# A change to a kernel

A Trainium2 kernel in raw Bass. Each change is traced through the code before it is run; then its result is given, and at the end why.

## The inputs

From the reference program:

~~~python
D_MODEL = 1024
BATCH = 1
SEQ = 256
DEPTH = 1
D_MIX = D_MODEL
ATTN_HEAD_DIM = 64
ATTN_HEADS = (D_MIX // 2) // ATTN_HEAD_DIM
ATTN_KV_HEADS = 2
ATTN_WIDTH = ATTN_HEADS * ATTN_HEAD_DIM
ATTN_KV_WIDTH = ATTN_KV_HEADS * ATTN_HEAD_DIM
WINDOW = 128
BLOCK = 128
ROPE_THETA = 10000.0
GLA_HEADS = 4
GLA_WIDTH = D_MIX - ATTN_WIDTH
GLA_DV = GLA_WIDTH // GLA_HEADS
GLA_DK = GLA_DV // 2
GLA_QK_WIDTH = GLA_HEADS * GLA_DK
GLA_GATE_RANK = 16
GLA_GATE_TAU = 16.0
GLA_CHUNK = 64
D_FF = 2816
PLE_DIM = 256
EPS = 1e-6
IN_SIZES = (ATTN_WIDTH, ATTN_KV_WIDTH, ATTN_KV_WIDTH,
            GLA_QK_WIDTH, GLA_QK_WIDTH, GLA_WIDTH, GLA_GATE_RANK, GLA_WIDTH)
D_IN = sum(IN_SIZES)
DEPTH_2 = 2
N_AB_LAYERS = (DEPTH_2 + 1) // 2
N_C_LAYERS = DEPTH_2 // 2
M_HEADS = 4
M_QK_DIM = 64
M_V_DIM = 128
M_CHUNK = 64
GATE_SOFTCAP = 15.0
G_HEADS = 4
G_K_DIM = 128
G_V_DIM = 128
G_CHUNK = 64
SHORT_CONV = 4
C_HEADS = 8
C_K_DIM = D_MODEL // C_HEADS
C_V_DIM = D_MODEL // C_HEADS
C_CHUNK = 32
def setup_inputs(seed=0):
    out = dict(first_inputs(seed))
    for name, value in second_inputs(seed + 1).items():
        if name != "x":
            out[name + "_2"] = value
    return out
def setup_inputs(seed=0):
    import zlib
    import numpy as np
    out = dict(_drawn_inputs(seed))
    spreads = {}
    factors = {'q_norm': 6.104,
     'k_norm': 5.215,
     'attn_sinks': 31.34,
     'ple_gate_norm': 3.801,
     'ffn_conv_b_2': 2.739}
    for name, (base, spread) in spreads.items():
        noise = np.random.default_rng([zlib.crc32(name.encode()), seed]).standard_normal(out[name].shape)
        drawn = base * np.exp(spread * noise) if base else spread * noise
        out[name] = __import__('jax').numpy.asarray(drawn.astype(out[name].dtype))
    for name, factor in factors.items():
        out[name] = (out[name] * factor).astype(out[name].dtype)
    return out
~~~

## The kernel

This version passes the check below. Parts that the changes do not touch are left out, as marked.

~~~python
from contextlib import ExitStack
import numpy as np
import concourse.bass as bass
from concourse import mybir
F32 = mybir.dt.float32
F32R = mybir.dt.float32r
U32 = mybir.dt.uint32
ALU = mybir.AluOpType
ACT = mybir.ActivationFunctionType
AX_X = mybir.AxisListType.X
P = 128
SEQ = 256
NT = SEQ // P
D = 1024
KC = D // P
F = 2816
FC = F // P
GROUP = 256
GROUPS = F // GROUP
BANK = 512
# ... lines 21 to 23 left out
EPS = 1e-6
# ... lines 25 to 30 left out
def shape_constants():
    j = np.arange(P)[:, None]
    i = np.arange(P)[None, :]
    parts = {"ident": (j == i), "upper": (j <= i)}
# ... lines 35 to 57 left out
    def did(self, engine, name):
        assert name not in self.made, name
        self.count[engine] = self.count.get(engine, 0) + 1
        self.made[name] = (f"{engine}_done", self.count[engine])
        return self.sem(f"{engine}_done"), 1
    def after(self, name):
        if self.numbered is None:
            return self.sem("pe_done"), 1
        s, n = self.numbered[name]
        return self.sem(s), n
def build(nc, A, out, numbered, stop=None):
    const_at, _ = shape_constants()
    ctx = ExitStack()
    with ctx:
        steps = Steps(nc, ctx, numbered)
        after = steps.after
# ... lines 74 to 80 left out
        xh = sb("xh", [P, KC, SEQ], F32R)
        xl = sb("xl", [P, KC, SEQ], F32R)
        hidh = sb("hidh", [P, 2, 2, SEQ], F32R)
        hidl = sb("hidl", [P, 2, 2, SEQ], F32R)
# ... lines 85 to 90 left out
        psum = ctx.enter_context(nc.psum_tensor("psum", [P, 8, BANK], F32))
        class Columns:
            def __init__(self, tile):
                self.tile, self.n = tile, 0
            def take(self, n, parts=P):
                a = self.tile[0:parts, self.n:self.n + n]
                self.n += n
                assert self.n <= self.tile.shape[1], self.n
                return a
        few = Columns(small)
        def bank(b, a=0, n=BANK):
            return psum[:, b, a:a + n]
# ... lines 103 to 108 left out
        nrm = arena[:, 11776:13824].rearrange("p (t d) -> p t d", t=NT)
        emb = arena[:, 0:2048].rearrange("p (t d) -> p t d", t=NT)
        sgm = arena[:, 2048:4096].rearrange("p (t d) -> p t d", t=NT)
# ... lines 112 to 114 left out
        lo_done = sem("lo_done")
        used = sem("used")
# ... lines 117 to 119 left out
        hid_lo = sem("hid_lo")
# ... lines 121 to 123 left out
        params = sem("params")
        x_in = [sem(f"x_in{t}") for t in range(NT)]
        ident_in = sem("ident_in")
# ... lines 127 to 140 stand in the diff
            gain_at[name] = (n, counts[n % 2])
        def pool_gain(pool, name):
            n, _ = gain_at[name]
            if n >= 2:
                pool.wait_ge(*after(GAINS[n - 2][2]))
            at = 0
            for v in GAINS[n][1]:
# ... lines 148 to 160 left out
        FFN = SWIGLU + CONVFF
        first_slot, total_slots = {}, 0
        for part, slots in PARTS:
            first_slot[part] = total_slots
            total_slots += slots
        def sp_slot(sp, s, i, shape, parts):
            if not (isinstance(i, int) and s + RING * i < RING):
                sp.wait_ge(lo_done, 2 * (s - RING) + 2 + 2 * RING * i)
# ... lines 169 to 173 left out
        def sp_gate_up(sp, s, i, n, g):
            wg, wu, _ = FFN[n]
# ... lines 176 to 204 left out
        def split_hi(act, p, shape=(4, 512), i=0):
# ... lines 206 to 209 left out
            r, hi, _ = piece_of(p, shape)
            nc.scalar.activation(hi, r, ACT.Copy).then_inc(hi_done, 1)
        def split_lo(dve, p, shape=(4, 512), i=0):
            dve.wait_ge(hi_done, p + 1 + 2 * RING * i)
            r, hi, lo = piece_of(p, shape)
            nc.vector.tensor_tensor(lo, r, hi.bitcast(F32), ALU.subtract).then_inc(lo_done, 1)
        def weights(p, a, b):
            return (whi[:, p % RING, 0:a * b].rearrange("p (a b) -> p a b", a=a),
                    wlo[:, p % RING, 0:a * b].rearrange("p (a b) -> p a b", a=a))
        def three(pe_out, sh, sl, mh, ml, start, stop):
            nc.tensor.matmul(pe_out, sh, mh, start=start, stop=False, skip_group_check=True)
            nc.tensor.matmul(pe_out, sh, ml, start=False, stop=False, skip_group_check=True)
            return nc.tensor.matmul(pe_out, sl, mh, start=False, stop=stop, skip_group_check=True)
        def pe_turn(pe, X, t, b, to, tile, ready):
            pe.wait_ge(*after(ready))
            for c in range(4):
                last = nc.tensor.transpose(bank(to, c * P, P), tile[:, t, b * BANK + c * P:b * BANK + c * P + P], ident)
            last.then_inc(*steps.did("pe", f"{X}.T{t}{b}"))
# ... lines 228 to 230 left out
        def act_turn(act, X, t, b, at):
            src, hi, _ = turned(t, b, at)
            act.wait_ge(*after(f"{X}.T{t}{b}"))
            nc.scalar.activation(hi, src, ACT.Copy).then_inc(*steps.did("act", f"{X}.xh{t}{b}"))
        def dve_turn(dve, X, t, b, at):
            src, hi, lo = turned(t, b, at)
            dve.wait_ge(*after(f"{X}.xh{t}{b}"))
            nc.vector.tensor_tensor(lo, src, hi.bitcast(F32), ALU.subtract).then_inc(*steps.did("dve", f"{X}.xl{t}{b}"))
        half_power = few.take(64)
        def pool_rstd(pool, name, total, n, count, scratch):
            nc.gpsimd.tensor_scalar(scratch, total, 1.0 / count, EPS, ALU.mult, ALU.add)\
                .then_inc(*steps.did("pool", f"{name}.mean"))
            pool.wait_ge(*after(f"{name}.mean"))
            nc.gpsimd.tensor_tensor(scratch, scratch, half_power[:, 0:n], ALU.pow)\
                .then_inc(*steps.did("pool", name))
        ADD = {"ffn0": 0.5, "mix0o": 1.0, "ffn1": 0.5}
        POST = {"abo": "abp", "ffn2": "ffn2p", "hgo": "hgp", "ffn3": "ffn3p"}
# ... lines 248 to 256 stand in the diff
        def product_ready(prev, t, b):
            if (t, b) == (1, 1):
# ... lines 259 to 326 stand in the diff
                nc.vector.tensor_tensor(cut(nrm, t, b), bank(2 * t + b), g[:, b * BANK:b * BANK + BANK], ALU.mult)\
                    .then_inc(*steps.did("dve", f"{prev}.p{t}{b}"))
# ... lines 329 to 404 stand in the diff
        def pe_piece(pe, p, hi, lo, start, i=0, tile=None):
            pe.wait_ge(lo_done, p + 1 + 2 * RING * i)
            wh, wl = weights(p, 1, D)
            for t, b in BANKS:
                if tile in (None, t):
                    tok, col = slice(t * P, t * P + P), slice(b * BANK, b * BANK + BANK)
# ... lines 411 to 428 stand in the diff
                wait_turned(pe, part, 0)
# ... lines 430 to 436 stand in the diff
        def pe_unit(pe, p, rows=(), columns=(), shape=(4, 512), which=(0, 1, 2, 3), tile=None):
            for k in which:
                pe.wait_ge(lo_done, p + k + 1)
                wh, wl = weights(p + k, shape[0] // 2, shape[1])
                for kk in range(2):
                    kc = 2 * k + kk
                    for c0, c1, outs, starts in rows:
                        for t in range(NT) if tile is None else (tile,):
                            tok = slice(t * P, t * P + P)
                            last = three(outs[t], xh[:, kc, tok], xl[:, kc, tok], wh[:, kk, c0:c1], wl[:, kk, c0:c1],
# ... lines 447 to 450 left out
                if tile != 0:
                    last.then_inc(used, 1)
# ... lines 453 to 455 left out
        def splits(split, eng, p, shape=(4, 512), which=(0, 1, 2, 3)):
            for k in which:
                split(eng, p + k, shape)
        def pe_gate_up(pe, n, g, q, p, i):
            if not isinstance(g, int) or n * GROUPS + g >= 2:
                pe.wait_ge(hid_lo, g + n * GROUPS - 1)
            for k in range(4):
                if isinstance(g, int) and g == 0 and k % 2 == 0:
                    wait_turned(pe, f"ffn{n}", k // 2)
                pe.wait_ge(lo_done, p + k + 1 + 2 * RING * i)
                wh, wl = weights(p + k, 2, 512)
                for kk in range(2):
                    kc = 2 * k + kk
                    for c in range(2):
                        for j in range(2):
                            col = slice(256 * j + 128 * c, 256 * j + 128 * c + 128)
# ... lines 472 to 474 left out
                last.then_inc(used, 1)
        def pe_down(pe, n, g, q, p, i):
            pe.wait_ge(hid_lo, g + n * GROUPS + 1)
            for c in range(2):
                pe_piece(pe, p + c, hidh[:, q, c, :], hidl[:, q, c, :], False, i)
        def pe_ffn(pe, n):
# ... lines 481 to 484 left out
            for b in range(4):
                nc.tensor.matmul(bank(b), zero_r[:, :], xh[:, 0:2, :], start=True, stop=True, skip_group_check=True)
            def body(i):
                for half in range(2):
                    q = p + 4 + 6 * half
                    pe_gate_up(pe, n, i * 2 + half + 1, (half + 1) % 2, q, i)
                    pe_down(pe, n, i * 2 + half, half, q + 4, i)
            ffn_loop(pe, body)
# ... lines 493 to 504 stand in the diff
            G0 = n * GROUPS
            first = isinstance(g, int) and g == 0
            act.wait_ge(used, p + 2 * RING * i - (0 if first else 2))
# ... lines 508 to 516 left out
            act.wait_ge(conv_all, g + (G0 - 2 * GROUPS) + 1)
# ... lines 518 to 520 left out
        def dve_hidden(dve, n, g, q, i):
# ... lines 522 to 527 left out
            dve.wait_ge(conv_mid, g + (G0 - 2 * GROUPS) + 1)
            for k, done in ((1, conv_one), (0, conv_all)):
                if k == 0:
                    dve.wait_ge(conv_one, g + (G0 - 2 * GROUPS) + 1)
# ... lines 532 to 549 left out
        def act_ffn(act, n, following):
            p = 2 * first_slot[f"ffn{n}"]
            def body(i):
                for half in range(2):
                    q, g = p + 4 + 6 * half, i * 2 + half
                    early = 4 if isinstance(g, int) and g == 0 else 2
# ... lines 556 to 575 left out
            tail_splits(13)
            act_hid_hi(act, n, g, 0, b + 16, 0)
# ... lines 578 to 584 stand in the diff
                for half in range(2):
                    q, g = p + 4 + 6 * half, i * 2 + half
                    early = 4 if isinstance(g, int) and g == 0 else 2
                    for k in range(early):
                        split_lo(dve, q + k, i=i)
                    dve_hidden(dve, n, g, half, i)
                    for k in range(early, 4):
# ... lines 592 to 607 left out
            tail_splits(13)
            dve_hid_lo(dve, n, g, 0)
# ... lines 610 to 616 stand in the diff
            if st in ("ple", "ab"):
                first_pieces(split, eng, st, (4, 5))
        def first_pieces(split, eng, st, which):
            for k in which if st in stages else ():
                if st in ("ple", "ab"):
                    first, shape = (2 * first_slot["emb"], (2, D)) if st == "ple" else (2 * first_slot["ab"], (8, 16))
                    split(eng, first + k, shape if k < 2 else (4, 512) if st == "ab" else (2, D))
                else:
                    split(eng, 2 * first_slot[st] + k)
# ... lines 626 to 692 left out
        def dve_a_sums(dve):
            sq = sqa.rearrange("p (t n) -> p t n", t=NT)
            ss = a_ss.rearrange("p (t k) -> p t k", t=NT)
# ... lines 696 to 698 left out
        def dve_a_rows(dve):
# ... lines 700 to 716 left out
            for name, n, out_, heads in (("k", kn, kr, 2), ("q", qn, qr, 8)):
# ... lines 718 to 721 left out
                lo, hi = slice(0, 32), slice(32, 64)
# ... lines 723 to 927 left out
        def dve_level_l(dve, X, n, half, q, k, e, l, ready=()):
# ... lines 929 to 1106 left out
        def dve_mix0(dve):
# ... lines 1108 to 1139 left out
            for t in range(NT):
                dve_turn(dve, "mix0o", t, 1, 6 + t)
            out_splits(split_lo, dve, "mix0o", (7,))
            first_pieces(split_lo, dve, "ffn1", (0, 1))
        def pe_turn_p(pe):
            for c in range(2):
                for t in range(NT):
                    last = nc.tensor.transpose(bank(6, c * 256 + t * P, P), p_rows[:, t, c * P:c * P + P], ident)
# ... lines 1148 to 1158 stand in the diff
            p = 2 * first_slot["emb"]
            for c in range(2):
                pe.wait_ge(lo_done, p + c + 1)
# ... lines 1162 to 1168 stand in the diff
            pe_out_last(pe, "ple")
        def made(t):
            return psum[:, 4 + 2 * t:6 + 2 * t, :]
        def act_ple(act):
            total = emb_sums[0]
            act.wait_ge(used, 2 * first_slot["ple"])
            for t in range(NT):
                nc.scalar.activation(rows(sgm[:, t, :]), made(t), ACT.Square, accum_out=total[:, t:t + 1])\
# ... lines 1177 to 1183 stand in the diff
            for t in range(NT):
                pool.wait_ge(*after(f"emb.ss{t}"))
                pool_rstd(pool, f"emb.r{t}", total[:, t:t + 1], 1, D, r[:, t:t + 1])
        def dve_ple(dve):
            _, r = emb_sums
            g = gain_of(dve, "emb")
            for t in range(NT):
                dve.wait_ge(*after(f"emb.r{t}"))
# ... lines 1192 to 1198 stand in the diff
        Y = {"dk": arena[:, 0:1024], "dq": arena[:, 1024:2048], "dv": arena[:, 2048:3072], "mqk": arena[:, 8192:9216]}
        krow, qrow, vb = arena[:, 3072:4096], arena[:, 4096:5120], arena[:, 5120:6144]
        kb, kbT, kT2, qT2 = arena[:, 6144:7168], arena[:, 7168:8192], arena[:, 0:1024], arena[:, 1024:2048]
# ... lines 1202 to 1223 left out
        def pe_conv_unit(pe, name, ready=()):
# ... lines 1225 to 1228 left out
        def act_conv_first(act, name):
            act.wait_ge(used, ab_p[name] + 4)
            b = conv_banks(name)
            for c in range(4):
                last = nc.scalar.activation(Y[name][:, c * 256:c * 256 + 256], bank(b[c // 2], (c % 2) * 256, 256), ACT.Identity,
                                            scale=conv_tap(name, 3, c))
            last.then_inc(*steps.did("act", f"{name}.c3"))
        def dve_conv_rest(dve, name):
            b = conv_banks(name)
            for k in (2, 1, 0):
                dve.wait_ge(*after(f"{name}.c{k + 1}"))
                lag = 3 - k
                for c in range(4):
                    y = Y[name][:, c * 256 + lag:c * 256 + 256]
                    last = nc.vector.scalar_tensor_tensor(y, bank(b[c // 2], (c % 2) * 256, 256 - lag), conv_tap(name, k, c), y,
                                                          ALU.mult, ALU.add)
                last.then_inc(*steps.did("dve", f"{name}.c{k}"))
        def act_conv_silu(act, name):
            act.wait_ge(*after(f"{name}.c0"))
# ... lines 1248 to 1254 stand in the diff
                        for kk in range(4):
                            kc = 4 * m + kk
                            tok = slice(t * P, t * P + P)
                            last = three(bank(7, t * 16, 16), xh[:, kc, tok], xl[:, kc, tok], wh[:, kk, :], wl[:, kk, :],
                                         start=(kc == 0 and t == 0), stop=(kc == KC - 1))
                        if t == 1:
                            last.then_inc(used, 1)
                pe_unit(pe, ab_p["mv"], rows=[(0, 512, [bank(0), bank(1)], (True, True))], which=(k,), tile=t)
            pe_between(pe, "ab", piece)
            pe_conv_unit(pe, "mqk")
        def dve_gates(dve):
            dve.wait_ge(used, ab_p["small"] + 2)
            z, src = by_t(gz), bank(7, 0, 32).rearrange("p (t n) -> p t n", t=NT)
            b = spread["ab_m_gate_bias_2"].unsqueeze(1).broadcast_to([P, NT, 8])
            nc.vector.tensor_tensor(z[:, :, 0:8], src[:, :, 0:8], b, ALU.add).then_inc(*steps.did("dve", "gate.if"))
            dt = spread["ab_g_dt_bias_2"].unsqueeze(1).broadcast_to([P, NT, 4])
            nc.vector.tensor_tensor(z[:, :, 8:12], src[:, :, 8:12], dt, ALU.add).then_inc(*steps.did("dve", "gate.a"))
            nc.vector.tensor_copy(z[:, :, 12:16], src[:, :, 12:16]).then_inc(*steps.did("dve", "gate.b"))
        def act_gates(act):
            act.wait_ge(*after("gate.b"))
            nc.scalar.activation(by_t(gth), by_t(gz)[:, :, 0:8], ACT.Tanh, scale=1.0 / 15.0).then_inc(*steps.did("act", "gate.th"))
# ... lines 1276 to 1279 left out
            nc.scalar.activation(e[:, :, 4:8], e[:, :, 4:8], ACT.Exp, scale=-1.0).then_inc(*steps.did("act", "gate.ea"))
            nc.scalar.activation(e[:, :, 0:4], by_t(gcap)[:, :, 4:8], ACT.Exp, scale=-1.0).then_inc(*steps.did("act", "gate.ef"))
# ... lines 1282 to 1768 left out
        h_at, h_cross = (arena[:, 9216:10240], hq[0]), arena[:, 10240:10752]
        h_sil = (arena[:, 10752:11776], hk[0])
# ... lines 1771 to 1777 stand in the diff
        H_BANK = {0: 0, 1: 4, 2: 2, 3: 6, 4: 2, 5: 6, 6: 6, 7: 2}
        LEVEL_BANK = (0, 4)
        O_BANK = (2, 6)
        LEVEL_ORDER = [8, 0, 1, 2, 3, 4, 5, 6, 7]
        LEAD = 2
        AFTER = [1, 1, 1, 2, 1, 2, 1, 1, 2, 1, 1, 1, 2, 1, 2, 2, 0, 0]
        H_STEPS = [(u, n) for u in range(2) for n in LEVEL_ORDER]
        def pieces_after(g):
            first = LEAD + sum(AFTER[:g])
# ... lines 1787 to 1789 left out
        def dve_bounds(dve):
            nc.vector.tensor_tensor(lb_d, lb_logits[:, 8:16], lb_logits[:, 0:8], ALU.subtract).then_inc(*steps.did("dve", "lb.d"))
        def act_bounds(act):
            act.wait_ge(*after("lb.d"))
            nc.scalar.activation(lb, lb_d, ACT.Sigmoid).then_inc(*steps.did("act", "lb.s"))
            nc.scalar.activation(rest, lb_d, ACT.Sigmoid, scale=-1.0).then_inc(*steps.did("act", "lb.rest"))
# ... lines 1796 to 1798 left out
        def act_h_forget(act, u):
            act.wait_ge(used, hu(HF[u]) + 4)
            f = wide2(H_BANK[HF[u]])
            nc.scalar.activation(hb[u], f, ACT.Sigmoid).then_inc(*steps.did("act", f"hf{u}.s"))
            nc.scalar.activation(hk[u], f, ACT.Sigmoid, scale=-1.0).then_inc(*steps.did("act", f"hf{u}.k"))
# ... lines 1804 to 1806 left out
            for x in range(4):
                t = slice(x * SEQ, x * SEQ + SEQ)
                col = slice(4 * u + x, 4 * u + x + 1)
# ... lines 1810 to 1892 left out
        def dve_h_exponents(dve, m):
            u, n = divmod(m, 8)
            ready = [f"hb{u}{x}" for x in range(4)] + ([f"h{(m - 2) // 8}.l{(m - 2) % 8}"] if m >= 2 else [])
            dve_level_x(dve, f"h{u}", n, ALL_LEVELS[n], hb[u], h_e[u][n % 2], ready)
        def dve_h_decayed(dve, m):
            u, n = divmod(m, 8)
            if m >= 2:
                v, k = divmod(m - 2, 8)
                ready = [f"h{v}.P{k}"]
            else:
                ready = []
# ... lines 1904 to 1917 left out
        def act_h_square(act, u):
            act.wait_ge(*after(f"h{u}.O"))
            b = O_BANK[u]
            nc.scalar.activation(by_t(h_sq[u]), psum[:, b:b + 2, :], ACT.Square).then_inc(*steps.did("act", f"ho{u}.sq"))
        def act_h_rstd(act, u):
            act.wait_ge(*after(f"ho{u}.ss"))
            nc.scalar.activation(h_r[u], h_ss[u], ACT.Ln, scale=1.0 / P, bias=eps_col).then_inc(*steps.did("act", f"ho{u}.lr"))
            act.wait_ge(*after(f"ho{u}.lr"))
            nc.scalar.activation(h_r[u], h_r[u], ACT.Exp, scale=-0.5).then_inc(*steps.did("act", f"ho{u}.r"))
        def dve_h_sums(dve, u):
            dve.wait_ge(*after(f"ho{u}.sq"))
            nc.vector.tensor_reduce(h_ss[u], h_sq[u].rearrange("p (k d) -> p k d", d=P), AX_X, ALU.add).then_inc(*steps.did("dve", f"ho{u}.ss"))
        def dve_h_out_gain(dve, u):
# ... lines 1931 to 1933 left out
            nc.vector.tensor_tensor(mix[:, :, 512 * u:512 * u + 512], psum[:, b:b + 2, :],
                                    g[:, 512 * u:512 * u + 512].unsqueeze(1).broadcast_to([P, NT, 512]), ALU.mult)\
                .then_inc(*steps.did("dve", "hg.last" if u else "ho0.g"))
        def dve_h_out_gate(dve, u, t):
            dve.wait_ge(*after("hg.last" if u else "ho0.g"))
# ... lines 1939 to 1942 left out
                last = nc.vector.scalar_tensor_tensor(m, m, h_r[u][:, 4 * t + x:4 * t + x + 1], tok_head(h_sil[u])(t, x),
                                                      ALU.mult, ALU.mult)
# ... lines 1945 to 1952 stand in the diff
                    pe.wait_ge(*after("hs1"))
                    for t in range(NT):
                        pe_turn(pe, "hgo", t, 0, 6 + t, mix, f"hgo.m0{t}")
# ... lines 1956 to 2084 left out
        def pool_params(pool):
# ... lines 2086 to 2102 left out
            for dst, src in loads:
                pool.dma_start(dst, src).then_inc(params, 16)
# ... lines 2105 to 2121 left out
                at += n
            last.then_inc(*steps.did("dve", "params"))
        STAGES = ["ffn0", "mix0", "ffn1", "ple", "ab", "ffn2", "hg", "ffn3"]
# ... lines 2125 to 2131 stand in the diff
        def _(sp):
            sp.dma_start(h[:, 0, :], A["x"][0, 0:P, :]).then_inc(x_in[0], 16)
            for st in stages:
                if st.startswith("ffn"):
                    sp_ffn(sp, int(st[3]))
                elif st == "mix0":
                    sp_mix0(sp)
                else:
                    for part in {"ple": ("emb", "ple"), "ab": ("ab", "abo"), "hg": ("hg", "hgo")}[st]:
# ... lines 2141 to 2143 left out
            for t, b in BANKS:
                sp.wait_ge(*after(f"{last}.h{t}{b}"))
                sp.dma_start(cut(o, t, b), cut(h, t, b)).then_inc(out_sem, 16)
            sp.wait_ge(out_sem, 64)
        @block.gpsimd
        def _(pool):
            nc.gpsimd.memset(half_power, -0.5).then_inc(*steps.did("pool", "half_power"))
            gains = iter([g[0] for g in GAINS])
            next_gain(pool, gains)
            pool.wait_ge(*after("half_power"))
            for prev, st in steps_of:
# ... lines 2155 to 2166 left out
                if st == "ple":
# ... lines 2168 to 2170 left out
                if st == "ab":
                    pool_ab(pool, gains)
                if st == "hg":
                    pool_hg(pool, gains)
# ... lines 2175 to 2180 stand in the diff
                if st and st.startswith("ffn"):
                    act_ffn(act, int(st[3]), following[st])
                if st == "mix0":
                    act_mix0(act)
                if st == "ple":
                    act_ple(act)
                if st == "ab":
                    act_ab(act)
                if st == "hg":
                    act_hg(act)
        @block.vector
        def _(dve):
            nc.vector.memset(zero_r[:, :].bitcast(F32), 0.0).then_inc(*steps.did("dve", "zero_r"))
            nc.vector.memset(ones, 1.0).then_inc(*steps.did("dve", "ones"))
            nc.vector.memset(eps_col, EPS).then_inc(*steps.did("dve", "eps_col"))
# ... lines 2196 to 2209 left out
        def _(pe):
# ... lines 2211 to 2224 left out
def kernel(**inputs):
# ... lines 2226 to 2231 left out
    def program(numbered):
        nc = _bacc.Bacc("TRN2", target_bir_lowering=False, num_devices=1)
        A = {name[3:]: nc.dram_tensor(name, a.shape, _mybir.dt.from_np(a.dtype), kind="ExternalInput").ap()
# ... lines 2235 to 2237 left out
    _, numbering = program(None)
    nc, _ = program(numbering)
    r = _run(nc, [arrays], core_ids=[0])
    return r.results[0]["out_0"]
~~~

## The check

Each version is built for the chip and then run in the instruction-level simulator with its race detector on. The run must end, and the outputs must be finite and agree with the reference within bounds. A version can fail by a data race, a semaphore race, a deadlock, NaN or inf, wrong values, a read of memory that it has not written, or a refusal by the build. The simulator fills memory that was never written with NaN and refuses most reads of bytes that still belong to an earlier tile.

## Change 1, to the kernel above

~~~diff
--- before.py
+++ after.py
@@ -127,14 +127,14 @@
         gains_in = [sem(f"gain_in{n}") for n in range(2)]
         out_sem = sem("stored")
         ng = A["norm_gains_2"]
-        GAINS = [("ffn0", [A["ffn1_norm"][0]], "ffn0.w11"), ("mix0", [A["mix_norm"][0]], "mix0.w11"),
-                 ("ffn1", [A["ffn2_norm"][0]], "ffn1.w11"), ("emb", [A["ple_norm"][0]], "emb.e1"),
-                 ("ple", [A["ple_gate_norm"][0]], "ple.w11"),
-                 ("ab", [ng[0, 0]], "ab.w11"), ("abh", [A["ab_m_norm_2"][0], A["ab_g_norm_2"][0]], "ab.last"),
+        GAINS = [("ffn0", [A["ffn1_norm"][0]], "ffn0.n11"), ("mix0", [A["mix_norm"][0]], "mix0.n11"),
+                 ("ffn1", [A["ffn2_norm"][0]], "ffn1.n11"), ("emb", [A["ple_norm"][0]], "emb.e1"),
+                 ("ple", [A["ple_gate_norm"][0]], "ple.n11"),
+                 ("ab", [ng[0, 0]], "ab.n11"), ("abh", [A["ab_m_norm_2"][0], A["ab_g_norm_2"][0]], "ab.last"),
                  ("abp", [ng[0, 1]], "abo.p11"),
-                 ("ffn2", [ng[0, 2]], "ffn2.w11"), ("ffn2p", [ng[0, 3]], "ffn2.p11"),
-                 ("hg", [ng[1, 0]], "hg.w11"), ("hgh", [A["c_norm_2"][0]], "hg.last"), ("hgp", [ng[1, 1]], "hgo.p11"),
-                 ("ffn3", [ng[1, 2]], "ffn3.w11"), ("ffn3p", [ng[1, 3]], "ffn3.p11")]
+                 ("ffn2", [ng[0, 2]], "ffn2.n11"), ("ffn2p", [ng[0, 3]], "ffn2.p11"),
+                 ("hg", [ng[1, 0]], "hg.n11"), ("hgh", [A["c_norm_2"][0]], "hg.last"), ("hgp", [ng[1, 1]], "hgo.p11"),
+                 ("ffn3", [ng[1, 2]], "ffn3.n11"), ("ffn3p", [ng[1, 3]], "ffn3.p11")]
         gain_at, counts = {}, [0, 0]
         for n, (name, parts, last_use) in enumerate(GAINS):
             counts[n % 2] += 16 * len(parts)
@@ -248,9 +248,10 @@
         TILE_FIRST = ("mix0", "ple", "ab")
         BANKS = [(t, b) for t in range(NT) for b in range(2)]
         sums = {}
+        eps_col, few_exp = few.take(1), few.take(1)
         def row_sums(X):
             if X not in sums:
-                sums[X] = (few.take(4), few.take(NT), few.take(NT))
+                sums[X] = (few.take(4), few.take(NT))
             return sums[X]
         def cut(tile, t, b):
             return tile[:, t, b * BANK:b * BANK + BANK]
@@ -259,68 +260,113 @@
                 return used, 2 * (first_slot[prev] + dict(PARTS)[prev])
             return after(f"{prev}.acc{t}{b}")
         def act_squares(act, src, total, t, b, done):
-            nc.scalar.activation(cut(nrm, t, b), src, ACT.Square, accum_out=total[:, 2 * t + b:2 * t + b + 1])\
+            nc.scalar.activation(cut(nrm, t, b), src, ACT.Square, scale=float(D) ** -0.5, accum_out=total[:, 2 * t + b:2 * t + b + 1])\
                 .then_inc(*steps.did("act", done))
         def act_between(act, prev, X):
+            post = prev in POST
             def product_squares(t, b):
-                if prev in POST:
-                    act.wait_ge(*product_ready(prev, t, b))
-                    act_squares(act, bank(2 * t + b), row_sums(prev)[0], t, b, f"{prev}.ps{t}{b}")
-            for t, b in BANKS[:3]:
-                product_squares(t, b)
-            if prev == "ple":
-                for t, b in BANKS:
-                    act.wait_ge(*product_ready(prev, t, b))
-                    nc.scalar.activation(cut(sgm, t, b), bank(2 * t + b), ACT.Sigmoid).then_inc(*steps.did("act", f"ple.g{t}{b}"))
-            if X is None:
+                act.wait_ge(*product_ready(prev, t, b))
+                act_squares(act, bank(2 * t + b), row_sums(prev)[0], t, b, f"{prev}.ps{t}{b}")
+            def gate(t, b):
+                act.wait_ge(*product_ready(prev, t, b))
+                nc.scalar.activation(cut(sgm, t, b), bank(2 * t + b), ACT.Sigmoid).then_inc(*steps.did("act", f"ple.g{t}{b}"))
+            def squares(t, b):
+                wait_h(act, prev, t, b)
+                act_squares(act, cut(h, t, b), row_sums(X)[0], t, b, f"{X}.ss{t}{b}")
+            def turn(t, b):
+                act_turn(act, X, t, b, 2 * t + b)
+            if prev not in ("x", "ple"):
+                nc.scalar.activation(few_exp, eps_col, ACT.Exp)
+            if post:
+                product_squares(0, 0)
+                product_squares(0, 1)
+                act_rstd(act, prev, "ps", 0)
+                if X:
+                    squares(0, 0)
+                    squares(0, 1)
+                    act_rstd(act, X, "ss", 0)
+                product_squares(1, 0)
                 product_squares(1, 1)
-                return
-            total, _, r = row_sums(X)
-            def squares(t):
-                for b in range(2):
-                    wait_h(act, prev, t, b)
-                    act_squares(act, cut(h, t, b), total, t, b, f"{X}.ss{t}{b}")
-            def scale(t, b):
-                act.wait_ge(*after(f"{X}.r{t}"))
-                act.wait_ge(*after(f"{X}.w{t}{b}"))
-                nc.scalar.activation(cut(nrm, t, b), cut(nrm, t, b), ACT.Identity, scale=r[:, t:t + 1])\
-                    .then_inc(*steps.did("act", f"{X}.n{t}{b}"))
-            product_squares(1, 1)
-            squares(0)
-            scale(0, 0)
-            scale(0, 1)
-            squares(1)
-            act_turn(act, X, 0, 0, 0)
-            act_turn(act, X, 0, 1, 1)
-            more_pieces(split_hi, act, X)
-            for b in range(2):
-                scale(1, b)
-            for b in range(2):
-                act_turn(act, X, 1, b, 2 + b)
+                act_rstd(act, prev, "ps", 1)
+                if X:
+                    turn(0, 0)
+                    turn(0, 1)
+                    squares(1, 0)
+                    squares(1, 1)
+                    act_rstd(act, X, "ss", 1)
+            elif X in TILE_FIRST:
+                if prev == "ple":
+                    gate(0, 0)
+                    gate(0, 1)
+                squares(0, 0)
+                squares(0, 1)
+                if prev != "ple":
+                    act_rstd(act, X, "ss", 0)
+                if prev == "ple":
+                    gate(1, 0)
+                first_pieces(split_hi, act, X, (2,))
+                if prev != "ple":
+                    squares(1, 0)
+                turn(0, 0)
+                if prev == "ple":
+                    gate(1, 1)
+                if X == "ple":
+                    act.wait_ge(used, 2 * first_slot["ple"])
+                turn(0, 1)
+                if prev == "ple":
+                    squares(1, 0)
+                first_pieces(split_hi, act, X, (3,))
+                squares(1, 1)
+                if prev != "ple":
+                    act_rstd(act, X, "ss", 1)
+                more_pieces(split_hi, act, X)
+            else:
+                squares(0, 0)
+                squares(0, 1)
+                act_rstd(act, X, "ss", 0)
+                squares(1, 0)
+                if prev == "x":
+                    squares(1, 1)
+                    act_rstd(act, X, "ss", 1)
+                turn(0, 0)
+                turn(0, 1)
+                if prev != "x":
+                    squares(1, 1)
+                    act_rstd(act, X, "ss", 1)
+            if X:
+                turn(1, 0)
+                turn(1, 1)
         def wait_h(eng, prev, t, b):
             if prev == "x":
                 if b == 0:
                     eng.wait_ge(x_in[t], 16)
             else:
                 eng.wait_ge(*after(f"{prev}.h{t}{b}"))
+        def act_rstd(act, part, ss, t):
+            total, r = row_sums(part)
+            m = r[:, t:t + 1]
+            act.wait_ge(*after(f"{part}.{ss}{t}0"))
+            nc.scalar.activation(m, total[:, 2 * t:2 * t + 1], ACT.Identity, bias=eps_col).then_inc(*steps.did("act", f"{part}.{ss}m{t}"))
+            act.wait_ge(*after(f"{part}.{ss}{t}1"))
+            act.wait_ge(*after(f"{part}.{ss}m{t}"))
+            nc.scalar.activation(m, total[:, 2 * t + 1:2 * t + 2], ACT.Ln, bias=m).then_inc(*steps.did("act", f"{part}.{ss}n{t}"))
+            act.wait_ge(*after(f"{part}.{ss}n{t}"))
+            nc.scalar.activation(m, m, ACT.Exp, scale=-0.5).then_inc(*steps.did("act", f"{part}.{ss}r{t}"))
         def pool_between(pool, prev, X):
-            for part, ss in ((prev, "ps"), (X, "ss")):
-                if (ss == "ps" and prev not in POST) or part is None:
-                    continue
-                total, mean, r = row_sums(part)
-                for t in range(NT):
-                    m = mean[:, t:t + 1]
-                    pool.wait_ge(*after(f"{part}.{ss}{t}0"))
-                    nc.gpsimd.tensor_scalar(m, total[:, 2 * t:2 * t + 1], 1.0 / D, EPS, ALU.mult, ALU.add)\
-                        .then_inc(*steps.did("pool", f"{part}.{ss}m{t}"))
-                    pool.wait_ge(*after(f"{part}.{ss}{t}1"))
-                    pool.wait_ge(*after(f"{part}.{ss}m{t}"))
-                    nc.gpsimd.tensor_scalar(m, total[:, 2 * t + 1:2 * t + 2], 1.0 / D, m, ALU.mult, ALU.add)\
-                        .then_inc(*steps.did("pool", f"{part}.{ss}n{t}"))
-                    pool.wait_ge(*after(f"{part}.{ss}n{t}"))
-                    nc.gpsimd.tensor_tensor(r[:, t:t + 1], m, half_power[:, 0:1], ALU.pow)\
-                        .then_inc(*steps.did("pool", f"{part}.{'pr' if ss == 'ps' else 'r'}{t}"))
+            if prev != "ple":
+                return
+            total, r = row_sums(X)
+            for t in range(NT):
+                m = r[:, t:t + 1]
+                pool.wait_ge(*after(f"{X}.ss{t}0"))
+                nc.gpsimd.tensor_scalar(m, total[:, 2 * t:2 * t + 1], EPS, None, ALU.add).then_inc(*steps.did("pool", f"{X}.ssm{t}"))
+                pool.wait_ge(*after(f"{X}.ss{t}1"))
+                pool.wait_ge(*after(f"{X}.ssm{t}"))
+                nc.gpsimd.tensor_tensor(m, m, total[:, 2 * t + 1:2 * t + 2], ALU.add).then_inc(*steps.did("pool", f"{X}.ssn{t}"))
+                pool.wait_ge(*after(f"{X}.ssn{t}"))
+                nc.gpsimd.tensor_tensor(m, m, half_power[:, 0:1], ALU.pow).then_inc(*steps.did("pool", f"{X}.ssr{t}"))
         def dve_between(dve, prev, X):
+            post = prev in POST
             def product_gain(t, b):
                 g = gain_of(dve, POST[prev])
                 dve.wait_ge(*after(f"{prev}.ps{t}{b}"))
@@ -329,76 +375,113 @@
             def gated(t, b):
                 dve.wait_ge(*after(f"ple.g{t}{b}"))
                 nc.vector.tensor_tensor(cut(sgm, t, b), cut(sgm, t, b), cut(emb, t, b), ALU.mult).then_inc(*steps.did("dve", f"ple.m{t}{b}"))
-            def prepare(t):
-                for b in range(2):
-                    if prev in POST:
-                        product_gain(t, b)
-                    if prev == "ple":
-                        gated(t, b)
-            def add(t):
-                for b in range(2):
-                    hh = cut(h, t, b)
-                    if prev in ADD:
-                        dve.wait_ge(*product_ready(prev, t, b))
-                        last = nc.vector.scalar_tensor_tensor(hh, bank(2 * t + b), ADD[prev], hh, ALU.mult, ALU.add)
-                    elif prev in POST:
-                        dve.wait_ge(*after(f"{prev}.pr{t}"))
-                        dve.wait_ge(*after(f"{prev}.p{t}{b}"))
-                        last = nc.vector.scalar_tensor_tensor(hh, cut(nrm, t, b), row_sums(prev)[2][:, t:t + 1], hh, ALU.mult, ALU.add)
-                    elif prev == "ple":
-                        dve.wait_ge(*after(f"ple.m{t}{b}"))
-                        last = nc.vector.tensor_tensor(hh, hh, cut(sgm, t, b), ALU.add)
-                    else:
-                        continue
-                    last.then_inc(*steps.did("dve", f"{prev}.h{t}{b}"))
-            def gained(t, b):
+            def add(t, b):
+                hh = cut(h, t, b)
+                if prev in ADD:
+                    dve.wait_ge(*product_ready(prev, t, b))
+                    last = nc.vector.scalar_tensor_tensor(hh, bank(2 * t + b), ADD[prev], hh, ALU.mult, ALU.add)
+                elif post:
+                    dve.wait_ge(*after(f"{prev}.psr{t}"))
+                    dve.wait_ge(*after(f"{prev}.p{t}{b}"))
+                    last = nc.vector.scalar_tensor_tensor(hh, cut(nrm, t, b), row_sums(prev)[1][:, t:t + 1], hh, ALU.mult, ALU.add)
+                else:
+                    gated(t, b)
+                    dve.wait_ge(*after(f"ple.m{t}{b}"))
+                    last = nc.vector.tensor_tensor(hh, hh, cut(sgm, t, b), ALU.add)
+                last.then_inc(*steps.did("dve", f"{prev}.h{t}{b}"))
+            def normed(t, b):
                 g = gain_of(dve, X)
-                dve.wait_ge(*after(f"{X}.ss{t}{b}"))
-                nc.vector.tensor_tensor(cut(nrm, t, b), cut(h, t, b), g[:, b * BANK:b * BANK + BANK], ALU.mult)\
-                    .then_inc(*steps.did("dve", f"{X}.w{t}{b}"))
-            prepare(0)
-            add(0)
-            if X is None:
-                prepare(1)
-                add(1)
+                dve.wait_ge(*after(f"{X}.ssr{t}"))
+                nc.vector.scalar_tensor_tensor(cut(nrm, t, b), cut(h, t, b), row_sums(X)[1][:, t:t + 1],
+                                               g[:, b * BANK:b * BANK + BANK], ALU.mult, ALU.mult)\
+                    .then_inc(*steps.did("dve", f"{X}.n{t}{b}"))
+            def turn(t, b):
+                dve_turn(dve, X, t, b, 2 * t + b)
+            if post:
+                product_gain(0, 0)
+                product_gain(0, 1)
+                add(0, 0)
+                add(0, 1)
+                if X:
+                    normed(0, 0)
+                    normed(0, 1)
+                product_gain(1, 0)
+                add(1, 0)
+                product_gain(1, 1)
+                add(1, 1)
+                if X:
+                    turn(0, 0)
+            elif X in TILE_FIRST:
+                add(0, 0)
+                add(0, 1)
+                normed(0, 0)
+                normed(0, 1)
+                add(1, 0)
+                first_pieces(split_lo, dve, X, (2,))
+                turn(0, 0)
+                add(1, 1)
+                turn(0, 1)
+                normed(1, 0)
+                normed(1, 1)
+                first_pieces(split_lo, dve, X, (3,))
+                more_pieces(split_lo, dve, X)
+                turn(1, 0)
+                turn(1, 1)
                 return
-            if prev == "x":
-                gained(0, 0)
-                gained(0, 1)
-                gained(1, 0)
-                gained(1, 1)
+            elif prev == "x":
+                normed(0, 0)
+                normed(0, 1)
+                normed(1, 0)
+                normed(1, 1)
                 for t, b in BANKS:
-                    dve_turn(dve, X, t, b, 2 * t + b)
+                    turn(t, b)
                 return
-            if prev in POST or prev == "ple":
-                prepare(1)
-            gained(0, 0)
-            gained(0, 1)
-            add(1)
-            if X in TILE_FIRST:
-                dve_turn(dve, X, 0, 0, 0)
-                dve_turn(dve, X, 0, 1, 1)
-            gained(1, 0)
-            gained(1, 1)
-            if X not in TILE_FIRST:
-                dve_turn(dve, X, 0, 0, 0)
-                dve_turn(dve, X, 0, 1, 1)
-            more_pieces(split_lo, dve, X)
-            dve_turn(dve, X, 1, 0, 2)
-            dve_turn(dve, X, 1, 1, 3)
-        def pe_between(pe, X, piece=None):
+            else:
+                add(0, 0)
+                add(0, 1)
+                normed(0, 0)
+                normed(0, 1)
+                add(1, 0)
+                add(1, 1)
+                turn(0, 0)
+            if X:
+                normed(1, 0)
+                normed(1, 1)
+                turn(1, 0)
+                turn(0, 1)
+                turn(1, 1)
+        EARLY_TURN = {"ffn0": 2, "mix0o": 2, "ffn1": 2, "ple": 3}
+        def pe_turn_first(pe, X):
             for b in range(2):
                 pe_turn(pe, X, 0, b, b, nrm, f"{X}.n0{b}")
-            if piece:
-                pe.wait_ge(*after(f"{X}.xl01"))
-                for k in range(3):
-                    piece(0, k)
+        def pe_turn_second(pe, X):
             for b in range(2):
                 pe_turn(pe, X, 1, b, 2 + b, nrm, f"{X}.n1{b}")
+        def pe_between(pe, X, piece=None):
+            prev = dict((st, p) for p, st in steps_of)[X]
+            if prev not in EARLY_TURN:
+                pe_turn_first(pe, X)
+            if X == "ple":
+                pe_turn_second(pe, X)
+                pe.wait_ge(*after("ple.xl01"))
+                for k in range(4):
+                    piece(0, k)
+                wait_turned(pe, X, 1)
+                for k in range(4):
+                    piece(1, k)
+                return
+            if piece:
+                pe.wait_ge(*after(f"{X}.xl00"))
+                piece(0, 0)
+                piece(0, 1)
+                pe.wait_ge(*after(f"{X}.xl01"))
+                piece(0, 2)
+            pe_turn_second(pe, X)
             if piece:
                 piece(0, 3)
-                wait_turned(pe, X, 1)
                 for k in range(4):
+                    if k % 2 == 0:
+                        wait_turned(pe, X, k // 2)
                     piece(1, k)
         def wait_turned(pe, X, b):
             pe.wait_ge(*after(f"{X}.xl1{b}"))
@@ -411,18 +494,30 @@
                     last = three(bank(2 * t + b), hi[:, tok], lo[:, tok], wh[:, 0, col], wl[:, 0, col], start=start, stop=False)
             if tile != 0:
                 last.then_inc(used, 1)
-        def pe_last_pieces(pe, X, p, parts, start=False):
-            for t, b in BANKS:
+        def pe_last_pieces(pe, X, p, parts, split=(), ready={}):
+            following = dict(steps_of).get(X)
+            early = EARLY_TURN.get(X) if following else None
+            rest = [n for n in range(len(parts)) if n not in split]
+            order = [(0, b, n) for b in range(2) for n in split]
+            order += [(0, b, n) for b in range(2) for n in rest]
+            order += [(1, b, n) for b in range(2) for n in range(len(parts))]
+            waited = set()
+            for t, b, n in order:
+                if n not in waited:
+                    waited.add(n)
+                    if n in ready:
+                        pe.wait_ge(*ready[n])
+                    pe.wait_ge(lo_done, p + n + 1)
+                if (t, b, n) == (1, 1, early):
+                    pe_turn_first(pe, following)
+                hi, lo = parts[n]
                 tok, col = slice(t * P, t * P + P), slice(b * BANK, b * BANK + BANK)
-                for n, (hi, lo) in enumerate(parts):
-                    if (t, b) == (0, 0):
-                        pe.wait_ge(lo_done, p + n + 1)
-                    wh, wl = weights(p + n, 1, D)
-                    last = three(bank(2 * t + b), hi[:, tok], lo[:, tok], wh[:, 0, col], wl[:, 0, col],
-                                 start=(start and n == 0), stop=(n == len(parts) - 1))
-                    if (t, b) == (1, 1):
-                        last.then_inc(used, 1)
-                if (t, b) != (1, 1):
+                wh, wl = weights(p + n, 1, D)
+                last = three(bank(2 * t + b), hi[:, tok], lo[:, tok], wh[:, 0, col], wl[:, 0, col],
+                             start=False, stop=(n == len(parts) - 1))
+                if (t, b) == (1, 1):
+                    last.then_inc(used, 1)
+                elif n == len(parts) - 1:
                     last.then_inc(*steps.did("pe", f"{X}.acc{t}{b}"))
         def pe_out(pe, part, k, tile=None):
             if k == 0 and tile is None:
@@ -430,7 +525,7 @@
             pe_piece(pe, 2 * first_slot[part] + k, xh[:, k, :], xl[:, k, :], k == 0, tile=tile)
         def pe_out_last(pe, part):
             wait_turned(pe, part, 1)
-            first = 6 if part == "ple" else 4
+            first = 4
             for k in range(4, first):
                 pe_out(pe, part, k)
             pe_last_pieces(pe, part, 2 * first_slot[part] + first, [(xh[:, k, :], xl[:, k, :]) for k in range(first, 8)])
@@ -493,12 +588,12 @@
             b = tail_at(p)
             for m in range(2):
                 pe_gate_up(pe, n, GROUPS - 2 + m, 1 - m, b + 4 * m, 0)
-            for m in range(2):
-                pe_down(pe, n, GROUPS - 3 + m, m, b + 8 + 2 * m, 0)
+            pe_down(pe, n, GROUPS - 3, 0, b + 8, 0)
+            pe.wait_ge(hid_lo, n * GROUPS + GROUPS - 1)
             if n == 1:
                 pe_turn_p(pe)
-            pe.wait_ge(hid_lo, n * GROUPS + GROUPS)
-            pe_last_pieces(pe, X, b + 12, [(hidh[:, 0, c, :], hidl[:, 0, c, :]) for c in range(2)])
+            pe_last_pieces(pe, X, b + 10, [(hidh[:, q, c, :], hidl[:, q, c, :]) for q in (1, 0) for c in range(2)],
+                           split=(0, 1), ready={2: (hid_lo, n * GROUPS + GROUPS)})
         def tail_at(p):
             return p + 4 + 6 * (GROUPS - 3)
         def act_hidden(act, n, g, q, p, i):
@@ -578,7 +673,6 @@
             first_pieces(split_hi, act, following, (0, 1))
             if n == 1:
                 act_turn_p(act)
-            first_pieces(split_hi, act, following, (2,) if n == 2 else (2, 3))
         def dve_ffn(dve, n, following):
             p = 2 * first_slot[f"ffn{n}"]
             def body(i):
@@ -610,7 +704,6 @@
             first_pieces(split_lo, dve, following, (0, 1))
             if n == 1:
                 dve_turn_p(dve)
-            first_pieces(split_lo, dve, following, (2,) if n == 2 else (2, 3))
         def rows(a):
             return a.rearrange("p (b n) -> p b n", b=2)
         def more_pieces(split, eng, st):
@@ -1148,11 +1241,11 @@
             last.then_inc(*steps.did("pe", "emb.T"))
         def act_turn_p(act):
             act.wait_ge(*after("emb.T"))
-            act.wait_ge(used, 2 * (first_slot["emb"] - 1))
-            nc.scalar.activation(hidh[:, 1], bank(6).rearrange("p (c t) -> p c t", c=2), ACT.Copy).then_inc(*steps.did("act", "emb.xh"))
+            act.wait_ge(used, tail_at(2 * first_slot["ffn1"]) + 8)
+            nc.scalar.activation(xh[:, 4:6, :], bank(6).rearrange("p (c t) -> p c t", c=2), ACT.Copy).then_inc(*steps.did("act", "emb.xh"))
         def dve_turn_p(dve):
             dve.wait_ge(*after("emb.xh"))
-            nc.vector.tensor_tensor(hidl[:, 1], bank(6).rearrange("p (c t) -> p c t", c=2), hidh[:, 1].bitcast(F32), ALU.subtract)\
+            nc.vector.tensor_tensor(xl[:, 4:6, :], bank(6).rearrange("p (c t) -> p c t", c=2), xh[:, 4:6, :].bitcast(F32), ALU.subtract)\
                 .then_inc(*steps.did("dve", "emb.xl"))
         def pe_ple(pe):
             pe.wait_ge(*after("emb.xl"))
@@ -1162,7 +1255,7 @@
                 wh, wl = weights(p + c, 1, D)
                 for t, b in BANKS:
                     tok, col = slice(t * P, t * P + P), slice(b * BANK, b * BANK + BANK)
-                    last = three(bank(4 + 2 * t + b), hidh[:, 1, c, tok], hidl[:, 1, c, tok], wh[:, 0, col], wl[:, 0, col],
+                    last = three(bank(4 + 2 * t + b), xh[:, 4 + c, tok], xl[:, 4 + c, tok], wh[:, 0, col], wl[:, 0, col],
                                  start=(c == 0), stop=(c == 1))
                 last.then_inc(used, 1)
             pe_between(pe, "ple", lambda t, k: pe_out(pe, "ple", k, tile=t))
@@ -1177,7 +1270,7 @@
                     .then_inc(*steps.did("act", f"emb.ss{t}"))
             out_splits(split_hi, act, "ple", range(4, 8))
             act.wait_ge(*after("emb.ss1"))
-            first_pieces(split_hi, act, "ab", (0, 1, 2, 3))
+            first_pieces(split_hi, act, "ab", (0, 1))
         emb_sums = few.take(NT), few.take(NT)
         def pool_ple(pool):
             total, r = emb_sums
@@ -1192,7 +1285,7 @@
                 nc.vector.scalar_tensor_tensor(rows(emb[:, t, :]), made(t), r[:, t:t + 1], rows(g), ALU.mult, ALU.mult)\
                     .then_inc(*steps.did("dve", f"emb.e{t}"))
             out_splits(split_lo, dve, "ple", (4, 5, 6, 7))
-            first_pieces(split_lo, dve, "ab", (0, 1, 2, 3))
+            first_pieces(split_lo, dve, "ab", (0, 1))
         ab_p = {"small": 2 * first_slot["ab"]}
         for n, name in enumerate(("mv", "mqk", "dk", "dq", "dv", "mo", "dg")):
             ab_p[name] = ab_p["small"] + 2 + 4 * n
@@ -1248,7 +1341,9 @@
             nc.scalar.activation(Y[name], Y[name], ACT.Silu).then_inc(*steps.did("act", f"{name}.y"))
         def pe_ab_first(pe):
             def piece(t, k):
-                if k == 0:
+                if k == (0 if t else 2):
+                    if t == 1:
+                        wait_turned(pe, "ab", 1)
                     for m in range(2):
                         pe.wait_ge(lo_done, ab_p["small"] + m + 1)
                         wh, wl = weights(ab_p["small"] + m, 4, 16)
@@ -1771,7 +1866,6 @@
         h_sq = (hk[0], arena[:, 6144:7168])
         lb_d, lb, rest = (few.take(8) for _ in range(3))
         h_ss, h_r = (few.take(8), few.take(8)), (few.take(8), few.take(8))
-        eps_col = few.take(1)
         wide2 = lambda b: psum[:, b:b + 2, :].rearrange("p b n -> p (b n)")
         hu = lambda n: piece_at("hg", n)
         HF, HQ, HV, HG = (0, 2), (1, 3), (4, 7), (5, 6)
@@ -1945,8 +2039,9 @@
             last.then_inc(*steps.did("dve", f"hgo.m{u}{t}"))
         def pe_hg(pe):
             pe_between(pe, "hg")
-            wait_turned(pe, "hg", 1)
             for p in range(hu(0), hu(2) + LEAD):
+                if p in (hu(0), hu(0) + 2):
+                    wait_turned(pe, "hg", (p - hu(0)) // 2)
                 pe_h_piece(pe, p)
             for g in range(len(H_STEPS)):
                 if g == 16:
@@ -2125,7 +2220,7 @@
         stages = STAGES[:STAGES.index(stop) + 1] if stop else STAGES
         ENDS = dict(zip(STAGES, ["ffn0", "mix0o", "ffn1", "ple", "abo", "ffn2", "hgo", "ffn3"]))
         steps_of = list(zip(["x"] + [ENDS[st] for st in stages], stages + [None]))
-        LATE = {"x": (0, 1, 2, 3), "mix0o": (2, 3), "abo": (2, 3), "ffn2": (3,), "hgo": (2, 3)}
+        LATE = {"x": (0, 1, 2, 3), "mix0o": (2, 3), "abo": (2, 3), "ffn2": (2, 3), "hgo": (2, 3)}
         following = dict(zip(stages, stages[1:] + [None]))
         block = ctx.enter_context(nc.Block())
         @block.sync
@@ -2175,6 +2270,7 @@
         @block.scalar
         def _(act):
             act_loads(act)
+            act.wait_ge(*after("eps_col"))
             for prev, st in steps_of:
                 act_between(act, prev, st)
                 first_pieces(split_hi, act, st, LATE.get(prev, ()))
~~~

### Trace

1. Hunks in order.
   - GAINS: the last-use names change from `.w11` to `.n11`.
   - `row_sums` drops one column pair. `eps_col` is taken earlier, and `few_exp` is new.
   - `act_between`, `pool_between` and `dve_between` are reordered. The rstd moves to ACT as Ln/Exp, except after `ple`, where it stays on Pool. DVE now fuses gain and rstd into `nrm`.
   - `pe_between` and `pe_last_pieces`: tile 0 transposes move into the last pieces (`EARLY_TURN`, banks 0 and 1). Four tail parts replace two.
   - `pe_out_last` for `ple` starts at 4. The FFN tail merges group 9's down product into the last pieces.
   - Pieces 2 and 3 leave the FFN tails, and `LATE` for `ffn2` becomes (2, 3).
   - `act_turn_p`, `dve_turn_p` and `pe_ple` move from `hidh[:, 1]` to `xh[:, 4:6]`.
   - `ab` pieces 2 and 3 move out of the ple stage, and the small `ab` product moves to k=2 on tile 0.
   - `pe_hg` splits its turned wait. ACT waits on `eps_col` at the start.

2. Normalization values. `scale=float(D) ** -0.5` inside Square makes each accumulated half a share of the mean. Identity adds `eps_col`, Ln takes the second half with `bias=m`, and Exp with -0.5 gives the inverse root. Each of the three waits on the one before: `ss..0`, then `ssm`, `ss..1`, then `ssn`. The Pool form after `ple` adds EPS, adds the second half, then takes the power, with waits on its own increments. DVE reads `row_sums(X)[1]` after `ssr{t}`. The arithmetic agrees with the old formula.

3. Is `eps_col` written before ACT reads it? DVE memsets it with `did("dve", "eps_col")`, and `act.wait_ge(*after("eps_col"))` precedes the loop. `few_exp` is written only by ACT and never read in the printed lines; the Trainium skill describes the ScalarE queue as strict FIFO, and waits on later ACT increments separate the rewrites.

4. `nrm` reuse, abo to ffn2, tile 0. ACT writes it (`ps00`), DVE rewrites it (`p00`, after `ps00`), and the add reads it (`h00`, after `psr0`). ACT `squares(0, 0)` waits on `h00`. DVE `normed` waits on `ssr0`, which follows `ss00` and `ss01`. PE waits on `n00`. Every handover has a wait.

5. Can the early transpose overwrite live sums? For ffn0, at (1,1,2), `pe_turn_first` writes banks 0 and 1 after `mix0.n00` and `n01`. Those need `ssr0`, hence `h00` and `h01`, hence DVE's reads of banks 0 and 1 are complete. The open accumulation is in bank 3. For `ple` the ACT gate reads banks 0 and 1, and `g`, `m`, `h`, `ss`, `ssr`, `n` follow it. No shared bank is live.

6. Does that wait close a cycle? PE at (1,1,2) has already issued `acc10`. DVE needs add00, add01, normed00 and normed01 beforehand, and ACT needs squares00, squares01 and rstd 0. None needs (1,1) finished. For ple to ab, ACT `gate(1, 0)` needs only `acc10`; `gate(1, 1)` comes after `turn(0, 0)`, whose transposes wait only on tile 0. DVE `add(1, 1)` comes after `turn(0, 0)`. Pool supplies `ab.ssr0` from `ss00` and `ss01`. No cycle.

7. Ring of pieces. One loop body uses 12 pieces and strides `2 * RING * i`, so RING is 6 and piece p needs p-6 consumed. With b = p+52, the tail parts are b+10 to b+13 and the next stage starts at b+14. Pieces 0 and 1 need b+8 and b+9, consumed by `pe_down` of group 8. Piece 2 needs b+10 and piece 3 needs b+11, which increment `used` at (1,1) n=0 and n=1, before the early wait at n=2. Pieces 4 and 5 need b+12 and b+13, and `more_pieces` comes after `turn(0, 1)`. For `ple`, `ab` 0 and 1 need ple pieces 2 and 3, `ab` 2 and 3 need ple pieces 4 and 5; with early 3 these are reached first.

8. Hidden buffer of group 10. It reuses `hidh[:, 0]`, freed by group 8 (`used` b+10). The call passes b+16; its wait is left out. A wait that demanded group 9's release would block, because `used` for b+10 now comes after `ready={2: ...}`. By the loop, group g's argument base q has down(g-2) ending at q-6, and b+16-6 is b+10, which PE reaches. The count is consistent with the safe value.

9. `acc` signals and order. (0,0,0), (0,0,1), (0,1,0), (0,1,1), then (0,0,2), (0,0,3) with `acc00`. Each bank signals at n=3, and `used` increments once for each piece at (1,1). The banks were zeroed with `start=True`, so `start=False` adds.

10. Embedding in `xh[:, 4:6]`. ACT waits `used >= tail_at(...) + 8`, so gate_up of group 10 (b+4 to b+7) is read out. DVE follows `emb.xh`. Then ple's `turn(0, 1)` would overwrite chunks 4 to 7; `act.wait_ge(used, 2 * first_slot["ple"])` precedes it, meaning both emb pieces are consumed. PE reaches them without that turn. `pe_turn_p` writes bank 6 after `hid_lo` of group 9, the same condition as the removed `pe_down`.

11. Partially turned pieces. `ab` piece(0,0) and (0,1) read chunks 0 to 3 after `xl00` and write bank 0, whose transpose DVE has read by then. The small product reads all chunks at k=2, after `xl01`; on tile 1 `wait_turned(pe, "ab", 1)` precedes it. Tile 1 writes bank 1, free since `xl01`. mix0's piece function is left out; `pe_unit` with `which=(k,)` would read only chunks 2k and 2k+1.

12. `ffn` turns: DVE order 00, 10, 01, 11 in the POST path. `pe_gate_up` waits `xl10` for k<2, covering 00 and 10, and `xl11` for k>=2, covering all. `pe_hg` does the same at pieces 0 and 2. ACT produces 00, 01, 10, 11, so DVE's `turn(1, 0)` is merely later.

13. Removed Pool waits let Pool run ahead. Gain loads still wait `GAINS[n - 2][2]`, and `ffn*.n11` exists as a DVE step. The remaining Pool loop body is left out, so nothing further is decided from it.

14. Weighing. No printed line shows a missing order, cycle or wrong value. The riskiest new access is ACT's `turn(0, 1)` over the embedding in `xh[:, 4:6]`, closed by `act.wait_ge(used, 2 * first_slot["ple"])`. The remaining risk sits in unseen lines of mix0 and Pool. The forecast is a pass.

Verdict before the run: it passes the check (chance of passing: 77 in 100).

### Result

The version failed with a data race.

~~~text
PsumBankConflict: PSUM bank conflict (core 0): PE WRITE(psum) and the earlier DVE READ(psum) both use PSUM bank 1, partitions 0-31, and nothing orders them: the earlier instruction is DVE instruction #777 and engine PE is only synchronized with DVE instructions through #776.
Prior Instruction I-4271 : DVE TensorTensor wait:S[act_done]>=194 out=[dt.float32r@xl_set+1024:[[2048, 128], [256, 4], [1, 128]]] in=[dt.float32@psum_set+512:[[4096, 128], [1, 512]], dt.float32@xh_set+1024:[[2048, 128], [256, 4], [1, 128]]] op=AluOpType.subtract  update:S[dve_done]++1
Current Instruction I-9988 :  PE Matmult out=[dt.float32@psum_set+512:[[4096, 128], [1, 256]]] in=[dt.float32r@xh_set:[[2048, 128], [1, 256]], dt.float32r@whi_set+4352:[[6144, 128], [1, 128]]] start_tensor_calc=True stop_tensor_calc=False tile_size=(128, 128) tile_position=(0, 0) 
~~~

## Trying a fix

The earlier access, DVE #777, subtracts from bank 1 into `xl_set+1024`, chunk 4 of tile 0: that is `turn(0, 1)`, step `xl01`. The PE write starts a sum in bank 1 from `xh` chunk 0 over 256 tokens, with slot column 256. This fits the first unit of `pe_hg`, likely `pe_h_piece`, which is left out; `H_BANK[0]` with `wide2` spans banks 0 and 1. After `ffn2`, DVE turns 00, 10, 01, 11. The new `wait_turned(pe, "hg", 0)` covers only `xl10`, #776, one short of `xl01`. The old wait was for `xl11`. With both in bank 1, the repair must order that unit after `xl01`. Adding the wait in `pe_hg` leaves the turn order shared with the FFN stages alone. The printed `ab` and `ple` pieces already wait for the readers of their banks.

~~~diff
--- before.py
+++ after.py
@@ -2040,4 +2040,5 @@
         def pe_hg(pe):
             pe_between(pe, "hg")
+            pe.wait_ge(*after("hg.xl01"))
             for p in range(hu(0), hu(2) + LEAD):
                 if p in (hu(0), hu(0) + 2):
~~~

`hg.xl01` completes the last DVE read of bank 1 and, as a later DVE count, includes `xl00` and `xl10`. Banks 2 and 3 stay behind the `xl11` wait at the third piece. No cycle arises: `xl01` needs only transposes that PE has already issued and ACT turns that precede the late pieces. The remaining risk is a later fault in `hgo` or `ffn3`, whose printed handovers repeat those of `abo` and `ffn2`. A pass is likely. Chance of passing: 88 in 100.

The patched version passed the check.

The run confirms that ordering the first unit after `hg.xl01` cures the fault, with `hgo` and `ffn3` passing too; the patched version was not run on a chip. Naming `pe_h_piece` as the writer rests on left-out lines. The new wait includes `hg.xl10`, so `wait_turned(pe, "hg", 0)` is now redundant. Given up is the overlap of pieces 0 and 1 with `turn(0, 1)`. Turning 01 before 10 in `dve_between` is another place to mend.

## Why change 1 failed

Different engines that access one PSUM bank and quadrant need an order between them, whichever columns they touch: the message applies this rule, and the Trainium skill's PSUM page states it. Before the change, `wait_turned(pe, "hg", 1)` ahead of the loop kept every unit behind the last turn. A chip could be harmed (not run): a `PSUM_COLLISION`, or a matmul with `start=True` overwriting transposed values before the subtraction reads them.

The trace in hindsight. Step 12 went wrong: "`pe_hg` does the same at pieces 0 and 2." It checked that chunks 0 to 3 of `xh` and `xl` were complete for pieces 0 and 1, and took a wait that suffices for the operands to suffice for the output banks. Step 11 did ask the bank question for `ab`; step 12 did not ask it for `hg`.

The step even wrote down the DVE order 00, 10, 01, 11, which leaves bank 1 unread at `xl10`. `act_h_forget` reads `wide2(H_BANK[HF[u]])` after `hu(HF[u]) + 4`, which shows that the first unit fills two banks. Step 14's "No printed line shows a missing order" falls with it, and the access that it called riskiest was not the one that failed. The ACT side was safe: `xl10` waits for `xh10`, which ACT issues after `xh01`.

To carry over. When one wait for all transposes is split so that matmuls start on part of the operands, check the output banks too: list which banks other engines have still to read in their own queue order at the earlier wait, and compare them with the banks the first matmuls write.
